# Five accelerated block pairs, instead of four, in both attention output projections: new piece layout, step schedule, neighbour-sum buffers and semaphore counts

A Trainium2 kernel in raw Bass, reviewed for correctness before it was run.

## The reference

~~~python
import jax, jax.numpy as jnp
from jax import lax
import numpy as np
D_MODEL = 2048
BATCH = 1
SEQ = 256
DEPTH = 2
HEAD_DIM = 128
N_SB_HEADS = D_MODEL // (2 * HEAD_DIM)
N_FOX_HEADS = D_MODEL // (2 * HEAD_DIM)
SB_WIDTH = N_SB_HEADS * HEAD_DIM
FOX_WIDTH = N_FOX_HEADS * HEAD_DIM
IN_WIDTH = 3 * SB_WIDTH + 3 * FOX_WIDTH + N_FOX_HEADS
N_MLA_HEADS = 16
Q_LORA_RANK = 512
KV_LORA_RANK = 512
QK_NOPE_DIM = 128
QK_ROPE_DIM = 64
QK_HEAD_DIM = QK_NOPE_DIM + QK_ROPE_DIM
V_HEAD_DIM = 128
DOWN_WIDTH = Q_LORA_RANK + KV_LORA_RANK + QK_ROPE_DIM
D_FF = 4 * D_MODEL
BLOCK_Q = 128
ROPE_THETA = 10000.0
EPS = 1e-6
FORGET_BIAS_CENTER = 3.0
N_EVEN = (DEPTH + 1) // 2
N_ODD = DEPTH // 2
kernel_name = "hybrid_stickbreak_fox_mla_sqrelu"
def rmsnorm(x, g):
    x32 = x.astype(jnp.float32)
    y = x32 * lax.rsqrt(jnp.mean(x32 * x32, axis=-1, keepdims=True) + EPS)
    return (y * g.astype(jnp.float32)).astype(x.dtype)
def to_heads(t, n_heads):
    b, s, _ = t.shape
    return t.reshape(b, s, n_heads, -1).transpose(0, 2, 1, 3)
def query_blocks(q):
    b, h, s, d = q.shape
    return q.reshape(b, h, s // BLOCK_Q, BLOCK_Q, d).transpose(2, 0, 1, 3, 4)
def merge_blocks(o):
    nb, b, h, bq, d = o.shape
    return o.transpose(1, 0, 3, 2, 4).reshape(b, nb * bq, h * d)
def stick_breaking_attention(q, k, v):
    s = q.shape[2]
    scale = q.shape[-1] ** -0.5
    key_pos = jnp.arange(s)
    def one_block(args):
        qb, q0 = args
        z = jnp.einsum('bhqd,bhkd->bhqk', qb, k,
                       preferred_element_type=jnp.float32) * scale
        q_pos = q0 + jnp.arange(BLOCK_Q)
        strict = key_pos[None, :] < q_pos[:, None]
        log_beta = jax.nn.log_sigmoid(z)
        log_one_minus = jnp.where(strict, jax.nn.log_sigmoid(-z), 0.0)
        suffix = lax.cumsum(log_one_minus, axis=3, reverse=True) - log_one_minus
        w = jnp.where(strict, jnp.exp(log_beta + suffix), 0.0)
        return jnp.einsum('bhqk,bhkd->bhqd', w.astype(v.dtype), v,
                          preferred_element_type=jnp.float32).astype(v.dtype)
    starts = jnp.arange(s // BLOCK_Q, dtype=jnp.int32) * BLOCK_Q
    return merge_blocks(lax.map(one_block, (query_blocks(q), starts)))
def causal_softmax_attention(q, k, v, log_decay_cum=None):
    s = q.shape[2]
    scale = q.shape[-1] ** -0.5
    key_pos = jnp.arange(s)
    def one_block(args):
        qb, q0 = args
        logits = jnp.einsum('bhqd,bhkd->bhqk', qb, k,
                            preferred_element_type=jnp.float32) * scale
        if log_decay_cum is not None:
            f_q = lax.dynamic_slice_in_dim(log_decay_cum, q0, BLOCK_Q, axis=2)
            logits = logits + f_q[..., :, None] - log_decay_cum[..., None, :]
        q_pos = q0 + jnp.arange(BLOCK_Q)
        causal = key_pos[None, :] <= q_pos[:, None]
        p = jax.nn.softmax(jnp.where(causal, logits, -jnp.inf), axis=-1)
        return jnp.einsum('bhqk,bhkd->bhqd', p.astype(v.dtype), v,
                          preferred_element_type=jnp.float32).astype(v.dtype)
    starts = jnp.arange(s // BLOCK_Q, dtype=jnp.int32) * BLOCK_Q
    return merge_blocks(lax.map(one_block, (query_blocks(q), starts)))
def apply_rope(t, positions):
    half = t.shape[-1] // 2
    inv_freq = ROPE_THETA ** (-jnp.arange(half, dtype=jnp.float32) / half)
    ang = positions.astype(jnp.float32)[:, None, :, None] * inv_freq
    cos, sin = jnp.cos(ang), jnp.sin(ang)
    t32 = t.astype(jnp.float32)
    t1, t2 = t32[..., :half], t32[..., half:]
    return jnp.concatenate([t1 * cos - t2 * sin, t2 * cos + t1 * sin], axis=-1).astype(t.dtype)
def sb_fox_mixer(h, w_in, b_f, fox_q_g, fox_k_g, w_o):
    proj = h @ w_in
    cuts = np.cumsum([SB_WIDTH] * 3 + [FOX_WIDTH] * 3)
    q_sb, k_sb, v_sb, q_fx, k_fx, v_fx, f_logit = jnp.split(proj, cuts, axis=-1)
    o_sb = stick_breaking_attention(to_heads(q_sb, N_SB_HEADS),
                                    to_heads(k_sb, N_SB_HEADS),
                                    to_heads(v_sb, N_SB_HEADS))
    log_f = jax.nn.log_sigmoid(f_logit.astype(jnp.float32) + b_f.astype(jnp.float32))
    log_f_cum = jnp.cumsum(log_f, axis=1).transpose(0, 2, 1)
    q_f = rmsnorm(to_heads(q_fx, N_FOX_HEADS), fox_q_g)
    k_f = rmsnorm(to_heads(k_fx, N_FOX_HEADS), fox_k_g)
    o_fx = causal_softmax_attention(q_f, k_f, to_heads(v_fx, N_FOX_HEADS), log_f_cum)
    return jnp.concatenate([o_sb, o_fx], axis=-1) @ w_o
def mla_mixer(h, positions, w_down, q_a_g, kv_a_g, w_uq, w_ukv, q_g, k_g, w_o):
    b, s, _ = h.shape
    down = h @ w_down
    c_q, c_kv, k_pe = jnp.split(down, [Q_LORA_RANK, Q_LORA_RANK + KV_LORA_RANK], axis=-1)
    c_q = rmsnorm(c_q, q_a_g)
    c_kv = rmsnorm(c_kv, kv_a_g)
    q = to_heads(c_q @ w_uq, N_MLA_HEADS)
    kv = to_heads(c_kv @ w_ukv, N_MLA_HEADS)
    k_nope, v = kv[..., :QK_NOPE_DIM], kv[..., QK_NOPE_DIM:]
    k_pe = jnp.broadcast_to(k_pe[:, None], (b, N_MLA_HEADS, s, QK_ROPE_DIM))
    k = jnp.concatenate([k_nope, k_pe], axis=-1)
    q = rmsnorm(q, q_g)
    k = rmsnorm(k, k_g)
    q = jnp.concatenate([q[..., :QK_NOPE_DIM], apply_rope(q[..., QK_NOPE_DIM:], positions)], axis=-1)
    k = jnp.concatenate([k[..., :QK_NOPE_DIM], apply_rope(k[..., QK_NOPE_DIM:], positions)], axis=-1)
    o = causal_softmax_attention(q, k, v)
    return o @ w_o
def squared_relu_mlp(h, w_up, w_down):
    a = jnp.square(jax.nn.relu(h @ w_up))
    return a @ w_down
def setup_inputs(seed: int = 0) -> dict:
    key = jax.random.key(seed)
    ks = jax.random.split(key, 24)
    def dense(k, shape, fan_in):
        return jax.random.normal(k, shape, jnp.float32) * (fan_in ** -0.5)
    def gain(k, shape):
        return 1.0 + 0.02 * jax.random.normal(k, shape, jnp.float32)
    x = jax.random.normal(ks[0], (BATCH, SEQ, D_MODEL), jnp.float32)
    offsets = jax.random.randint(ks[1], (BATCH, 1), 0, 2048, dtype=jnp.int32)
    positions = offsets + jnp.arange(SEQ, dtype=jnp.int32)[None, :]
    return {
        "x": x,
        "positions": positions,
        "ln_mix_g": gain(ks[2], (DEPTH, D_MODEL)),
        "ln_mlp_g": gain(ks[3], (DEPTH, D_MODEL)),
        "sf_w_in": dense(ks[4], (N_EVEN, D_MODEL, IN_WIDTH), D_MODEL),
        "sf_b_f": FORGET_BIAS_CENTER + 0.1 * jax.random.normal(ks[5], (N_EVEN, N_FOX_HEADS), jnp.float32),
        "fox_q_g": gain(ks[6], (N_EVEN, HEAD_DIM)),
        "fox_k_g": gain(ks[7], (N_EVEN, HEAD_DIM)),
        "sf_w_o": dense(ks[8], (N_EVEN, SB_WIDTH + FOX_WIDTH, D_MODEL), SB_WIDTH + FOX_WIDTH),
        "mla_w_down": dense(ks[9], (N_ODD, D_MODEL, DOWN_WIDTH), D_MODEL),
        "mla_q_a_g": gain(ks[10], (N_ODD, Q_LORA_RANK)),
        "mla_kv_a_g": gain(ks[11], (N_ODD, KV_LORA_RANK)),
        "mla_w_uq": dense(ks[12], (N_ODD, Q_LORA_RANK, N_MLA_HEADS * QK_HEAD_DIM), Q_LORA_RANK),
        "mla_w_ukv": dense(ks[13], (N_ODD, KV_LORA_RANK, N_MLA_HEADS * (QK_NOPE_DIM + V_HEAD_DIM)), KV_LORA_RANK),
        "mla_q_g": gain(ks[14], (N_ODD, QK_HEAD_DIM)),
        "mla_k_g": gain(ks[15], (N_ODD, QK_HEAD_DIM)),
        "mla_w_o": dense(ks[16], (N_ODD, N_MLA_HEADS * V_HEAD_DIM, D_MODEL), N_MLA_HEADS * V_HEAD_DIM),
        "mlp_w_up": dense(ks[17], (DEPTH, D_MODEL, D_FF), D_MODEL),
        "mlp_w_down": dense(ks[18], (DEPTH, D_FF, D_MODEL), D_FF),
    }
def reference(x, positions, ln_mix_g, ln_mlp_g, sf_w_in, sf_b_f, fox_q_g, fox_k_g, sf_w_o,
              mla_w_down, mla_q_a_g, mla_kv_a_g, mla_w_uq, mla_w_ukv, mla_q_g, mla_k_g,
              mla_w_o, mlp_w_up, mlp_w_down):
    for layer in range(DEPTH):
        i = layer // 2
        h = rmsnorm(x, ln_mix_g[layer])
        if layer % 2 == 0:
            x = x + sb_fox_mixer(h, sf_w_in[i], sf_b_f[i], fox_q_g[i], fox_k_g[i], sf_w_o[i])
        else:
            x = x + mla_mixer(h, positions, mla_w_down[i], mla_q_a_g[i], mla_kv_a_g[i],
                              mla_w_uq[i], mla_w_ukv[i], mla_q_g[i], mla_k_g[i], mla_w_o[i])
        h = rmsnorm(x, ln_mlp_g[layer])
        x = x + squared_relu_mlp(h, mlp_w_up[layer], mlp_w_down[layer])
    return x
_drawn_inputs = setup_inputs
def setup_inputs(seed=0):
    import zlib
    import numpy as np
    out = dict(_drawn_inputs(seed))
    spreads = {}
    factors = {'ln_mix_g': 3.981,
     'sf_b_f': 40.848,
     'fox_q_g': 8.0,
     'fox_k_g': 8.0,
     'mla_q_a_g': 8.0,
     'mla_kv_a_g': 8.0,
     'mla_q_g': 8.0,
     'mla_k_g': 8.0}
    for name, (base, spread) in spreads.items():
        noise = np.random.default_rng([zlib.crc32(name.encode()), seed]).standard_normal(out[name].shape)
        drawn = base * np.exp(spread * noise) if base else spread * noise
        out[name] = __import__('jax').numpy.asarray(drawn.astype(out[name].dtype))
    for name, factor in factors.items():
        out[name] = (out[name] * factor).astype(out[name].dtype)
    return out
~~~

## The kernel before

This version passed the check below.

Parts that the change does not touch are left out, as marked.

~~~python
from contextlib import ExitStack
import math
import numpy as np
import concourse.bass as bass
from concourse import mybir
F32 = mybir.dt.float32
F32R = mybir.dt.float32r
I32 = mybir.dt.int32
ALU = mybir.AluOpType
ACT = mybir.ActivationFunctionType
AX_X = mybir.AxisListType.X
P = 128
T = 256
TT = T // P
D = 2048
KT = D // P
HD = 128
NHG = 8
D_FF = 8192
NB = D_FF // D
RANK = 512
NOPE, ROPE = 128, 64
HALF = ROPE // 2
QKD = NOPE + ROPE
EPS = 1e-6
THETA = 10000.0
NEG = -1e30
SB_SCALE = HD ** -0.5
MLA_SCALE = QKD ** -0.5
N = 512
AHEAD = 4
SLOTS = 4
GROUPS = 4
CKV = (RANK + ROPE) // 2
def full(matrix, col, width=N, k_tiles=KT):
    return [(matrix, 4, 4 * P * l, col, width) for l in range(k_tiles // 4)]
def output_chunks(matrix):
    pairs = [load for both in zip(full(matrix, N), full(matrix, 2 * N)) for load in both]
    return [("o0", "cols", full(matrix, 0)), ("set", "set", pairs), ("o3", "cols", full(matrix, 3 * N))]
def plan_chunks():
    first = []
    for g in range(GROUPS):
        for j, what in enumerate("qkv"):
            col = (3 * (g // 2) + j) * NHG * HD + (g % 2) * N
            if what == "v" and g == 1:
                first.append(("v1a", "rows", full("w_in", col, N // 2)))
                first.append(("v1b", "rows", full("w_in_f", col + N // 2, N // 2 + NHG)))
            else:
                first.append((f"{what}{g}", "rows", full("w_in", col)))
    first += output_chunks("w_o")
    second = [("ckva", "rows", full("w_down", RANK, CKV)),
              ("ckvb", "rows", full("w_down", RANK + CKV, CKV)),
              ("cq", "rows", full("w_down", 0))]
    for g in range(8):
        second.append((f"ukv{g}", "rows", full("w_ukv", g * N, N, 4)))
        second.append((f"uq{g}", "rows", full("w_uq", g * 2 * QKD, 2 * QKD, 4)))
    return first, second + output_chunks("mla_w_o")
MIX0, MIX1 = plan_chunks()
FAST_QUADS = 0, 1, 3, 4, 6, 7
PLAIN_QUADS = 2, 5
OUT_FAST = 1, 3, 5, 7
OUT_PLAIN = 0, 2, 4, 6
OUT_SET = 4 * len(OUT_FAST) + 2 * len(OUT_PLAIN)
OUT_U = (2, 0, 3, 1), (1, 2, 3, 0)
U_BUFFER = 0, 1, 2, 3, 0, 1
BLOCK_PIECES = 32 + 8 + 4 * len(FAST_QUADS) + 2 * len(PLAIN_QUADS) + 8
def pieces_in(chunk):
    return OUT_SET if chunk[1] == "set" else 2 * len(chunk[2])
P_MIX0 = 0
P_MLP0 = sum(pieces_in(c) for c in MIX0)
P_MIX1 = P_MLP0 + NB * BLOCK_PIECES
P_MLP1 = P_MIX1 + sum(pieces_in(c) for c in MIX1)
P_END = P_MLP1 + NB * BLOCK_PIECES
L_MLP0 = sum(len(c[2]) for c in MIX0)
L_MIX1 = L_MLP0 + 32 * NB
L_MLP1 = L_MIX1 + sum(len(c[2]) for c in MIX1)
def block_base(layer, b0):
    return (P_MLP0, P_MLP1)[layer] + BLOCK_PIECES * b0
def block_load(layer, b0):
    return (L_MLP0, L_MLP1)[layer] + 32 * b0
def block_no(layer, b0):
    return (NB + 1) * layer + 1 + b0
def mixer_no(mixer):
    return (NB + 1) * mixer
def fast_before(no):
    return sum(len(OUT_FAST if i % (NB + 1) == 0 else FAST_QUADS) for i in range(no))
def out_quad(q):
    return sum(4 if p in OUT_FAST else 2 for p in range(q))
def pair_loads(layer, b0, l):
    first = block_load(layer, b0) + 20 + 2 * l
    return (first, first + 1) if first % SLOTS != SLOTS - 1 else (first + 1, first)
def block_plan(layer, b0):
    load = block_load(layer, b0)
    plan = [("raw", load + j // 2, j % 2) for j in range(40)]
    for q in range(8):
        one, two = pair_loads(layer, b0, q // 2)
        if q in FAST_QUADS:
            m = FAST_QUADS.index(q)
            plan += [("raw", one, q % 2), ("t13", m, 0), ("t24", m, 0), ("b22", two, q % 2)]
        else:
            plan += [("raw", one, q % 2), ("raw", two, q % 2)]
    return plan + [("raw", load + j // 2, j % 2) for j in range(56, 64)]
def summed_count(no, m):
    return 32 * (fast_before(no) // 2 + m // 2 + 1)
def stepped_count(no, m):
    return 2 * (fast_before(no) + m + 1)
def output_plan(load):
    plan = []
    for q in range(8):
        one, two = load + q // 2 * 2, load + q // 2 * 2 + 1
        plan += [("raw", one, q % 2)]
        if q in OUT_FAST:
            m = OUT_FAST.index(q)
            plan += [("t13", m, 0), ("t24", m, 0), ("b22", two, q % 2)]
        else:
            plan += [("raw", two, q % 2)]
    return plan
def quad_at(q):
    return 40 + sum(4 if p in FAST_QUADS else 2 for p in range(q))
def all_pieces():
    out, seen = {}, set()
    def put(n, kind, load, half, count=0):
        out[n] = (kind, load, half, kind in ("raw", "b22") and load not in seen, count)
        if kind in ("raw", "b22"):
            seen.add(load)
    def put_planned(n, no, plan):
        for i, (kind, load, half) in enumerate(plan):
            count = {"t13": summed_count(no, load), "t24": stepped_count(no, load)}.get(kind, 0)
            put(n + i, kind, load, half, count)
    for mixer, (chunks, n, load) in enumerate(((MIX0, P_MIX0, 0), (MIX1, P_MIX1, L_MIX1))):
        for chunk in chunks:
            if chunk[1] == "set":
                put_planned(n, mixer_no(mixer), output_plan(load))
            else:
                for j in range(2 * len(chunk[2])):
                    put(n + j, "raw", load + j // 2, j % 2)
            n += pieces_in(chunk)
            load += len(chunk[2])
    for layer in range(2):
        for b0 in range(NB):
            put_planned(block_base(layer, b0), block_no(layer, b0), block_plan(layer, b0))
    return out
PIECES = all_pieces()
LAST_OF = {PIECES[n][1]: n for n in sorted(PIECES) if PIECES[n][0] in ("raw", "b22")}
def pieces_of(chunks, start):
    out, n = {}, start
    for chunk in chunks:
        if chunk[1] != "set":
            for l, (_, kts, _, _, width) in enumerate(chunk[2]):
                out[n + 2 * l] = out[n + 2 * l + 1] = (kts // 2, width)
        n += pieces_in(chunk)
    return out
SHAPES = {**pieces_of(MIX0, P_MIX0), **pieces_of(MIX1, P_MIX1)}
# ... lines 154 to 161 left out
AT = AT0, AT1 = chunk_starts(MIX0, P_MIX0), chunk_starts(MIX1, P_MIX1)
ROWS0 = {c[0]: n for n, c in enumerate(x for x in MIX0 if x[1] == "rows")}
ROWS1 = {c[0]: n + len(ROWS0) for n, c in enumerate(x for x in MIX1 if x[1] == "rows")}
LATENT = {"ckva": (0, 0, CKV), "ckvb": (0, CKV, RANK - CKV), "cq": (1, 0, RANK)}
UP0, UP1 = 0, 4 * NB
ADDED_WO0, ADDED_MLP0, ADDED_WO1, ADDED_MLP1 = 0, 4, 4 + 4 * NB, 8 + 4 * NB
DOWN_BANK = (4, 6, 0, 2)
LAST_TURNS = tuple(quad_at(8) + j for j in (3, 5, 7))
LAST_TURN_BANK = 0, 4, 6
OUT_TURN_BANK = 2, 6, 2
GAIN_COL = (0, 32, 16, 48)
FIRST = KT // 2
HALVED = 3
NORM_ADDED = (0, ADDED_WO0, ADDED_MLP0 + 4 * (NB - 1), ADDED_WO1)
def rows_bank(no):
    return 2 * ((no if no < len(ROWS0) else no - len(ROWS0)) % 2)
def out_bank(c):
    return 2 * ((c + 1) % 2)
def up_set(c):
    return (c + 1) % 2
def plan_steps():
# ... lines 183 to 188 left out
    for g in range(GROUPS):
        for e in range(4 if g else 0):
            h = 4 * (g - 1) + e
            for what, j in (("scores", 0), ("probs", 2), ("out", 4)):
                at(in_group(g, 6 * e + j), (what, h))
        for t, p in enumerate((12, 14, 20, 22)):
            at(in_group(g, p), ("turn", 4 * g + t))
    o = AT0["o0"]
# ... lines 197 to 226 left out
    for g in range(6):
        b = [AT1[f"ukv{g + i}"] if g + i < 8 else AT1["o0"] + 4 * (g + i - 8) for i in range(4)]
        h = 16 + 2 * g
        at(b[2] + 1, ("scores", h))
        at(b[2] + 2, ("scores", h + 1))
        at(b[2] + 3, ("probs", h))
        at(b[3], ("out", h), ("probs", h + 1))
        at(b[3] + 1, ("out", h + 1))
    o = AT1["o0"]
    at(o, ("scores", 28), ("turn", 37))
    at(o + 1, ("turn", 38), ("scores", 29))
    at(o + 2, ("turn", 39), ("probs", 28))
    at(o + 3, ("out", 28), ("probs", 29), ("scores", 30))
    at(o + 4, ("out", 29), ("probs", 30), ("scores", 31))
    at(o + 5, ("probs", 31), ("out", 30), ("out", 31))
    for at_ in (AT0, AT1):
        first, start, end = at_["o0"], at_["set"], at_["o3"]
        if at_ is AT0:
            sums, hi, lo = (1, 2, 4, 5), (2, 3, 5, 6), (4, 7, 8, 13)
        else:
            sums, hi, lo = (2, 3, 4, 5), (3, 4, 5, 6), (7, 11, 16, 22)
        for m, n in enumerate((first + 6, start + 1, start + 7, start + 13)):
            at(n, ("weight_sums", m))
        for i in range(4):
            at(first + sums[i], ("tokens", i))
            at(first + hi[i], ("tokens_hi", i))
            at(first + lo[i], ("tokens_lo", i))
        at(start + out_quad(7) - 1, ("join", 3))
        at(start + out_quad(7), ("join", 0))
        for i, parts in enumerate(((1,), (2, 3), (4, 5), (6, 7), (8, 9), (10, 11), (12,))):
            at(end - 2 + i, *(("combine", part) for part in parts))
        for c in range(3):
            at(end + 3 + 2 * c, ("turn_x", c))
    for at_, chunks in ((AT0, MIX0), (AT1, MIX1)):
        for name, kind, loads in chunks:
            if name == "q0":
                pass
            elif kind == "rows":
                at(at_[name] + 2 * len(loads) - 1, ("rows", name))
    at(AT1["ukv0"] - 1, ("latent_squares", 1))
    at(AT1["o0"] - 1, ("squares", "uq7"))
    for n in (AT0["o0"] - 1, AT0["o0"] + 5, AT1["o0"] - 1, AT1["o0"] + 5):
# ... lines 269 to 280 left out
STEPS = plan_steps()
def steps_after(n):
    return STEPS.get(n, [])
def build(nc, x, positions, ln_mix_g, ln_mlp_g, sf_w_in, sf_b_f, fox_q_g, fox_k_g, sf_w_o,
# ... lines 285 to 288 left out
    with ExitStack() as ctx:
        def sb(name, shape, dt=F32):
            return ctx.enter_context(nc.sbuf_tensor(name, shape, dt))
        def sem(name):
            return ctx.enter_context(nc.semaphore(name))
        x_tok = sb("x_tok", [P, TT, D])
        with nc.sbuf_tensor("h_plain", [P, KT, 2, T], F32) as h_plain:
# ... lines 296 to 300 left out
        with nc.sbuf_tensor("sd_nat", [P, 4, 2, P], F32R) as sd_nat:
            pass
        nat = sb("nat", [P, 2, TT, N])
        with nc.sbuf_tensor("mix_r", [P, 8192], F32R) as mix_r:
            pass
        mix = sb("mix", [P, 8192])
        with nc.sbuf_tensor("heads_r", [P, 7, 3 * P], F32R) as heads_r:
            pass
        heads = sb("heads", [P, 7, 3 * P])
        with nc.sbuf_tensor("side_r", [P, 2, T], F32R) as side_r:
# ... lines 311 to 313 left out
        with nc.sbuf_tensor("sd_last", [P, 4, 2, P], F32R) as sd_last:
# ... lines 315 to 362 left out
        kpe_r = side[:, 1].rearrange("p (s n) -> p s n", s=TT)
        kpe_t = side[:, 2].rearrange("p (s n) -> p s n", s=TT)
        ang = heads[:, 2, 0:2 * TT * HALF].rearrange("p (w s n) -> p w s n", w=2, s=TT)
        trig_n = heads[:, 3, 0:TT * HALF].rearrange("p (s n) -> p s n", s=TT)
        trig = heads[:, 4, 0:2 * TT * HALF].rearrange("p (w s n) -> p w s n", w=2, s=TT)
        s_buf = nat[:, 0].rearrange("p s (k t) -> p (s k) t", t=T)
        y_buf = nat[:, 1].rearrange("p s (k t) -> p (s k) t", t=T)
        zm, e0, sp, w_t = (lambda b: heads[:, b], heads[:, 2], lambda b: heads[:, 3 + b], lambda b: heads[:, 5 + b])
        sp_hi, sp_lo = (lambda b: heads_r[:, 5 + b], lambda b: heads_r[:, 3 + b])
        heads_flat = heads[:].rearrange("p b n -> p (b n)")
        u_sum = [mix[:, 4096 + 1024 * i:5120 + 1024 * i].rearrange("p (i n) -> p i n", i=2) for i in range(4)]
        v_sum = [heads_flat[:, 1024 * i:1024 * (i + 1)].rearrange("p (i n) -> p i n", i=2) for i in range(2)]
        a_sum = heads_flat[:, 2048:2560].rearrange("p (i t) -> p i t", i=4)
        c_sum = mix[:, 6144:8192].rearrange("p (i n) -> p i n", i=4)
        def sd_of(i):
            return sd[:, i] if i < 4 else (sd_last, sd_nat)[i - 4][:]
        def out_sd(i):
            return h[:, 2 * i:2 * i + 2].rearrange("p k s t -> p (k s t)").rearrange("p (q s t) -> p q s t", q=4, s=2)
        out_y = h_plain[:, 8]
        out_sum = [h_plain[:, 9 + i].rearrange("p s t -> p (s t)").rearrange("p (i t) -> p i t", i=4) for i in range(4)]
        def out_on_pool(n):
            return 16 <= n < 30
        def latent_tile(k):
            return a[:, 12 + k] if k < 4 else h[:, k]
        psum = ctx.enter_context(nc.psum_tensor("psum", [P, 8, N], F32))
        SCORES, PROBS, OUT, TURN = psum[:, 4], psum[:, 5], psum[:, 6], psum[:, 7]
        X1, X2, X3, X4, X5, X6, X7, X8 = X = [psum[:, b] for b in (2, 6, 4, 7, 0, 5, 1, 3)]
        OUT_X = [psum[:, b] for b in (0, 6, 4, 5, 2, 7, 3, 1)]
        def turn_bank(t):
            return SCORES if t == 16 else TURN
        def head_bank(n):
            return TURN if n % 16 >= 12 and n % 2 else OUT
        raw_loaded = [sem(f"raw_loaded{i}") for i in range(SLOTS)]
        x_loaded = [sem(f"x_loaded{s}") for s in range(FIRST)]
        first_turned, first_hi, first_split = sem("first_turned"), sem("first_hi"), sem("first_split")
        first_loaded = [sem(f"first_loaded{i}") for i in range(HALVED)]
        gain0_loaded = sem("gain0_loaded")
        pos_loaded, gains_loaded, vecs_loaded = sem("pos_loaded"), sem("gains_loaded"), sem("vecs_loaded")
        hi_done, lo_done = sem("hi_done"), sem("lo_done")
        f_loaded = [sem(f"f_loaded{i}") for i in range(SLOTS)]
        pieces_used = sem("pieces_used")
# ... lines 404 to 434 left out
        u_loaded, u_summed = ([sem(f"{name}{i}") for i in range(2)] for name in ("u_loaded", "u_summed"))
        t_step, a_step, sd_hi, sd_ready = sem("t_step"), sem("a_step"), sem("sd_hi"), sem("sd_ready")
        joint_copied, combined = sem("joint_copied"), sem("combined")
        half_summed, x_half, out_stored = sem("half_summed"), sem("x_half"), sem("out_stored")
# ... lines 439 to 441 left out
        def raw_piece(n):
# ... lines 443 to 447 left out
            if kind[0] == "t":
                if kind == "t13":
                    mixer = next((i for i, p in enumerate((P_MLP0, P_MLP1)) if AT[i]["set"] <= n < p), None)
                    pair = u_sum[(U_BUFFER if mixer is None else OUT_U[mixer])[load]]
                else:
                    pair = v_sum[load % 2]
# ... lines 454 to 463 left out
        def _(sp_):
            def free_slot(load, extra=0):
                if load >= SLOTS:
                    sp_.wait_ge(lo_done, LAST_OF[load - SLOTS] + 1 + extra)
                    if not isinstance(extra, int):
                        sp_.nop()
# ... lines 470 to 518 left out
            def mlp(layer):
                for b0 in range(NB):
                    mlp_block(layer, b0)
            def load_x(s):
# ... lines 523 to 529 left out
            mlp(1)
            final = ADDED_MLP1 + 4 * (NB - 1)
            for c in range(3):
                cols = slice(c * N, (c + 1) * N)
# ... lines 534 to 542 left out
        def _(pool):
            made = [0]
            def own(ins):
                made[0] += 1
                ins.then_inc(const_step, 1)
                pool.wait_ge(const_step, made[0])
            own(pool.memset(ident[:], 0.0))
            pool.affine_select(out=ident[:], in_=ident[:], compare_op=ALU.not_equal, fill=1.0, base=0,
# ... lines 551 to 558 left out
            for c in (0, 2 * P):
                pool.affine_select(out=sb_mask[:, c:c + P], in_=sb_mask[:, c:c + P], compare_op=ALU.is_gt,
                                   fill=NEG, base=0, pattern=[[1, P]], channel_multiplier=-1)
                last = pool.affine_select(out=sm_mask[:, c:c + P], in_=sm_mask[:, c:c + P], compare_op=ALU.is_ge,
                                          fill=NEG, base=0, pattern=[[-1, P]], channel_multiplier=1)
            last.then_inc(consts, 1)
            pool.wait_ge(consts, 2)
            pool.tensor_copy(ones_r, ones)
            pool.tensor_copy(ge_r, tri_ge).then_inc(consts, 1)
            def blocks(w, row, q):
                first, second = (slice(row + (2 * q + k) * P, row + (2 * q + k + 1) * P) for k in range(2))
                return w[first, N:2 * N], w[first, 2 * N:3 * N], w[second, 2 * N:3 * N]
            def u_blocks(layer, b0, m):
                return blocks(mlp_w_down[layer], b0 * D, FAST_QUADS[m])
            def fetch_u(u, which, b):
                pool.dma_start(u[:, 0], b[0]).then_inc(u_loaded[which], 16)
                pool.dma_start(u[:, 1], b[2]).then_inc(u_loaded[which], 16)
            def out_load(mixer, m):
                fetch_u(u_sum[OUT_U[mixer][m]], m % 2, blocks((sf_w_o, mla_w_o)[mixer][0], 0, OUT_FAST[m]))
            def out_add(mixer, m):
                count = summed_count(mixer_no(mixer), m)
                pool.wait_ge(u_loaded[m % 2], count)
                u = u_sum[OUT_U[mixer][m]]
                _, b12, _ = blocks((sf_w_o, mla_w_o)[mixer][0], 0, OUT_FAST[m])
                for i in range(2):
                    pool.dma_start(u[:, i], b12, accum_op=ALU.add).then_inc(u_summed[m % 2], 16)
            pool.wait_ge(cum_ready, 1)
            for n in range(NHG):
                if n >= 2:
                    pool.wait_ge(scores_done, NHG + n - 1)
                if n == 6:
                    pool.wait_ge(squared, 4)
                    out_load(0, 0)
                pool.tensor_scalar(side_r[:, n % 2], cum_j, pick[:, n:n + 1], None, ALU.mult).then_inc(decay_ready, 1)
            pool.wait_ge(out_done, 12)
            out_load(0, 1)
            out_add(0, 0)
            out_add(0, 1)
            pool.wait_ge(decay_ready, NHG)
            pool.wait_ge(scores_done, 16)
            out_load(0, 2)
            pool.wait_ge(out_done, 16)
            out_load(0, 3)
            out_add(0, 2)
            out_add(0, 3)
            def u_load(layer, b0, m):
                base = block_base(layer, b0)
                if m >= 4:
                    pool.wait_ge(lo_done, base + quad_at(FAST_QUADS[m - 4]) + 2)
                elif b0 == 0:
                    pool.wait_ge(lo_done, base + 8)
                elif m < 2:
                    pool.wait_ge(lo_done, base - BLOCK_PIECES + quad_at(FAST_QUADS[m + 4]) + 2)
                else:
                    pool.wait_ge(x_added, (ADDED_MLP0, ADDED_MLP1)[layer] + 4 * (b0 - 1) + 3)
                u = u_sum[U_BUFFER[m]]
                fetch_u(u, m % 2, u_blocks(layer, b0, m))
            def u_add(layer, b0, m):
                pool.wait_ge(u_loaded[m % 2], summed_count(block_no(layer, b0), m))
                u = u_sum[U_BUFFER[m]]
                _, b12, _ = u_blocks(layer, b0, m)
                for i in range(2):
                    pool.dma_start(u[:, i], b12, accum_op=ALU.add).then_inc(u_summed[m % 2], 16)
            def neighbour_sums(layer):
                for b0 in range(NB):
                    for m in (0, 2, 4):
                        u_load(layer, b0, m)
# ... lines 626 to 659 left out
                pool.wait_ge(q_roped, g + 1)
                if g >= 2:
                    split_out(16 + 2 * (g - 2))
                    split_out(16 + 2 * (g - 2) + 1)
            pool.wait_ge(out_done, 28)
            out_load(1, 0)
            pool.wait_ge(turned, 39)
            out_load(1, 1)
            split_out(28)
            out_add(1, 0)
            split_out(29)
            out_add(1, 1)
            pool.wait_ge(turned, 40)
            out_load(1, 2)
            pool.wait_ge(out_done, 32)
            out_load(1, 3)
            out_add(1, 2)
            out_add(1, 3)
            neighbour_sums(1)
        @block.scalar
        def _(act):
            own_steps = [0]
            def own(ins):
                own_steps[0] += 1
                ins.then_inc(act_step, 1)
                act.wait_ge(act_step, own_steps[0])
            def split_hi(n):
                kind, load, half, first, count = PIECES[n]
                if load < HALVED and kind == "raw":
                    act.wait_ge((raw_loaded if half else first_loaded)[load], 16)
                elif first:
                    act.wait_ge(raw_loaded[load % SLOTS], 16 * (load // SLOTS + 1))
                    if AT0["v1b"] <= n < AT0["q2"]:
                        act.wait_ge(f_loaded[load % SLOTS], 16)
                elif count:
                    act.wait_ge(u_summed[load % 2] if kind == "t13" else t_step, count)
                if n >= SLOTS:
# ... lines 697 to 773 left out
            def wide_rows(name, last_piece, no):
                act.wait_ge(pieces_used, last_piece + 1)
                act.wait_ge(r_ready, 1 + (no >= len(ROWS0)))
                banks = [psum[:, rows_bank(no) + tt] for tt in range(TT)]
                if name[:3] == "ukv":
# ... lines 779 to 868 left out
            def out_tokens_hi(mixer, i):
                made = fast_before(mixer_no(mixer)) + i
                act.wait_ge(a_step, 4 * made + 4)
                nc.scalar.copy(out_sd(i)[:, :, 0], out_sum[i]).then_inc(sd_hi, 1)
            def join(mixer, slot, n):
                act.wait_ge(pieces_used, n + 1)
                act.wait_ge(lo_done, AT[mixer]["set"] + out_quad(OUT_FAST[2]) + 2)
                nc.scalar.copy(c_sum[:, slot], OUT_X[0 if slot == 0 else 7]).then_inc(joint_copied, 1)
            def run_mixer(mixer, chunks, start, rows_no, norm):
# ... lines 878 to 924 left out
            def token_sums_hi(no, i):
                act.wait_ge(a_step, 4 * (fast_before(no) + i) + 4)
                nc.scalar.copy(sd_of(i)[:, :, 0], a_sum).then_inc(sd_hi, 1)
            def mlp_block(layer, b0):
# ... lines 929 to 941 left out
                for j in range(32, BLOCK_PIECES):
# ... lines 943 to 946 left out
                    for at, slot, bank in ((quad_at(7) - 1, 3, X8), (quad_at(7), 0, X1)):
                        if j == at:
                            act.wait_ge(pieces_used, base + at + 1)
                            act.wait_ge(lo_done, base + quad_at(FAST_QUADS[3]) + 2)
                            nc.scalar.copy(c_sum[:, slot], bank).then_inc(joint_copied, 1)
                    if layer == 0 and b0 == NB - 1 and j in LAST_TURNS:
# ... lines 953 to 961 left out
        def _(dve):
# ... lines 963 to 968 left out
            def split_lo(n):
                dve.wait_ge(hi_done, n + 1)
                v.tensor_tensor(half_piece(n, 1), raw_piece(n), half_piece(n, 0).bitcast(F32), ALU.subtract)\
                 .then_inc(lo_done, 1)
            stats = [0]
            def power(m, inv_count):
# ... lines 975 to 1167 left out
                if n < NHG:
                    b = n % 2
                    dve.wait_ge(probs_turned, n + 1)
                    v.tensor_tensor(zm(b), zm(b), PROBS[:, 0:3 * P], ALU.subtract).then_inc(probs_read, 1)
            def head_out(n):
                if not out_on_pool(n):
                    dve.wait_ge(out_hi, n + 1 if n < 16 else n - 13)
                    if n == 30:
                        dve.wait_ge(out_ready, 30)
                    v.tensor_tensor(a[:, n % KT, 1], head_bank(n)[:, 0:T], a[:, n % KT, 0].bitcast(F32), ALU.subtract)\
                     .then_inc(out_ready, 1)
            def out_weight_sums(mixer, m):
                no, q = mixer_no(mixer), OUT_FAST[m]
                one = (L_MLP0, L_MLP1)[mixer] - 12 + q // 2 * 2
                half_sums(one, q % 2, u_sum[OUT_U[mixer][m]], no, m)
            def out_tokens(mixer, i):
                made = fast_before(mixer_no(mixer)) + i
                k0 = 2 * OUT_FAST[i]
                if i == 0:
                    dve.wait_ge(pieces_used, AT[mixer]["o0"])
                dve.wait_ge(out_ready, 16 * mixer + k0 + 2)
                own(v.tensor_tensor(out_y, a[:, k0:k0 + 2, 0].bitcast(F32), a[:, k0:k0 + 2, 1].bitcast(F32), ALU.add))
                four_sums(out_sum[i], out_y, made)
            def out_tokens_lo(mixer, i):
                dve.wait_ge(sd_hi, fast_before(mixer_no(mixer)) + i + 1)
                v.tensor_tensor(out_sd(i)[:, :, 1], out_sum[i], out_sd(i)[:, :, 0].bitcast(F32), ALU.subtract)\
                 .then_inc(sd_ready, 1)
            def run_mixer(mixer, chunks, start, rows_no, norm):
                n = start
                for name, kind, loads in chunks:
                    for j in range(pieces_in((name, kind, loads))):
                        fill = any(what == "scores" for what, _ in steps_after(n))
                        if kind == "cols" and j == 2 * len(loads) - 1:
                            c = int(name[1])
                            dve.wait_ge(pieces_used, n + 1)
                            for tt in range(TT):
                                xc = x_tok[:, tt, c * N:(c + 1) * N]
# ... lines 1205 to 1209 left out
                        for what, arg in steps:
# ... lines 1211 to 1230 left out
                            elif what == "combine":
                                combine(mixer_no(mixer), arg, AT[mixer]["set"] + out_quad(7), OUT_X, plain_add)
                            elif what == "first_x":
                                first_x(arg)
# ... lines 1235 to 1259 left out
            def weight_sums(layer, b0, m):
                q = FAST_QUADS[m]
                one, _ = pair_loads(layer, b0, q // 2)
                half_sums(one, q % 2, u_sum[U_BUFFER[m]], block_no(layer, b0), m)
# ... lines 1264 to 1271 left out
            def token_sums(no, i):
                made = fast_before(no) + i
                if made:
                    dve.wait_ge(sd_ready, made)
                k0 = 2 * (FAST_QUADS[i] % 2)
                four_sums(a_sum, y_buf[:, k0:k0 + 2], made)
            def four_sums(sums, y, made):
                y11, y21, y12, y22 = (y[:, k, tt * P:(tt + 1) * P] for k in range(2) for tt in range(TT))
                v.tensor_tensor(sums[:, 0], y21, y22, ALU.subtract).then_inc(a_step, 1)
                v.tensor_tensor(sums[:, 2], y21, y11, ALU.subtract).then_inc(a_step, 1)
                dve.wait_ge(a_step, 4 * made + 1)
                v.tensor_tensor(sums[:, 1], y11, sums[:, 0], ALU.subtract).then_inc(a_step, 1)
                dve.wait_ge(a_step, 4 * made + 3)
                v.tensor_tensor(sums[:, 3], y12, sums[:, 1], ALU.subtract).then_inc(a_step, 1)
            def token_sums_lo(no, i):
                dve.wait_ge(sd_hi, fast_before(no) + i + 1)
                v.tensor_tensor(sd_of(i)[:, :, 1], a_sum, sd_of(i)[:, :, 0].bitcast(F32), ALU.subtract)                 .then_inc(sd_ready, 1)
            def add_x(tt, c, src):
# ... lines 1290 to 1332 left out
            def mlp_block(layer, b0):
                base, no = block_base(layer, b0), block_no(layer, b0)
                up0 = (UP0, UP1)[layer] + 4 * b0
                for c in range(4):
# ... lines 1337 to 1358 left out
                    token_sums(no, c + 1 if c else 0)
                sums = {34: 0, 37: 1, quad_at(2) - 3: 2, quad_at(3) - 1: 3, quad_at(5) - 2: 4, quad_at(6) - 1: 5}
                end = quad_at(8)
                joined = {end - 2: (1,), end - 1: (2, 3), end: (4, 5), end + 1: (6, 7), end + 2: (8, 9),
                          end + 3: (10, 11), end + 4: (12,)}
                ends = {39: 0, BLOCK_PIECES - 1: 3}
                for j in range(32, BLOCK_PIECES):
                    if j in ends:
                        c = ends[j]
                        final = layer == 1 and b0 == NB - 1 and c == 3
                        for tt in range(TT):
                            if final and tt == 0:
# ... lines 1371 to 1382 left out
                    if j == 35:
                        token_sums_lo(no, 5)
                    if j in sums:
                        weight_sums(layer, b0, sums[j])
                    for step in joined.get(j, ()):
# ... lines 1388 to 1400 left out
        def _(pe):
# ... lines 1402 to 1428 left out
            def first_piece(bank0):
# ... lines 1430 to 1437 left out
                for k in range(2):
                    for tt in range(TT):
                        mm(psum[:, bank0 + tt], h[:, k, 1, tt * P:(tt + 1) * P], hi[:, k], start=False, stop=False)
                pe.wait_ge(lo_done, 1)
                for k in range(2):
                    for tt in range(TT):
# ... lines 1444 to 1488 left out
            def other_gains():
                pe.wait_ge(gains_loaded, 16 * len(gain_rows))
                pe.wait_ge(first_split, FIRST)
                nc.tensor.transpose(psum[:, 7, 0:44], gain_in[1], ident[0:44, 0:44]).then_inc(gains_turned, 1)
# ... lines 1493 to 1602 left out
            def out_fast(mixer, n, q, added):
                first, last, i = q == OUT_FAST[0], q == OUT_FAST[-1], OUT_FAST.index(q)
                pe.wait_ge(sd_ready, fast_before(mixer_no(mixer)) + i + 1)
                s1, s2, s3, s4 = (tuple(out_sd(i)[:, j, s] for s in range(2)) for j in range(4))
                X1, X2, X3, X4, X5, X6, X7, _ = OUT_X
                begun = X2, X3, X4
                for i, parts in enumerate((((X1, tokens(2 * q, 0), 0), (X2, tokens(2 * q + 1, 0), 1)),
                                           ((X5, s1, 0), (X7, s3, 1)),
                                           ((X6, s2, 0), (X4, tokens(2 * q + 1, 1), 1)),
                                           ((X3, s4, 0),))):
                    pe.wait_ge(lo_done, n + i + 1)
                    if first and i == 1:
                        pe.wait_ge(x_added, added)
# ... lines 1616 to 1619 left out
            def out_plain(n, q):
                first, last = q == OUT_PLAIN[0], q == OUT_PLAIN[-1]
                _, X2, X3, X4, _, _, _, X8 = OUT_X
                for i, banks in enumerate(((X2, X4), (X3, X8))):
                    pe.wait_ge(lo_done, n + i + 1)
                    for half in range(2):
                        for tt in range(TT):
# ... lines 1627 to 1638 left out
            def run_mixer(mixer, chunks, start, rows_no, splits0, heads0, norm):
                n = start
                for name, kind, loads in chunks:
# ... lines 1642 to 1659 left out
                    else:
                        c = int(name[1])
                        if c == 0:
                            pe.wait_ge(rows_read, (len(ROWS0) if heads0 == 0 else len(ROWS0) + len(ROWS1)) - 1)
                        else:
                            pe.wait_ge(joint_copied, 2 * mixer_no(mixer) + 2)
                    for j in range(count):
                        kts, _ = shape_of(n)
                        if n == 0:
# ... lines 1669 to 1671 left out
                            continue
                        pe.wait_ge(lo_done, n + 1)
                        if kind == "cols":
                            if c == 0:
# ... lines 1676 to 1713 left out
            def fast_quad(n, q, added):
# ... lines 1715 to 1717 left out
                for i, parts in enumerate((((X1, tokens(2 * q, 0), 0), (X2, tokens(2 * q + 1, 0), 1)),
                                           ((X5, s1, 0), (X7, s3, 1)),
                                           ((X6, s2, 0), (X4, tokens(2 * q + 1, 1), 1)),
                                           ((X3, s4, 0),))):
                    pe.wait_ge(lo_done, n + i + 1)
                    if first and i == 2:
                        pe.wait_ge(x_added, added)
# ... lines 1725 to 1727 left out
            def plain_quad(n, q):
                first, last = q == PLAIN_QUADS[0], q == PLAIN_QUADS[-1]
                for i, banks in enumerate(((X2, X4), (X3, X8))):
                    pe.wait_ge(lo_done, n + i + 1)
                    for half in range(2):
                        for tt in range(TT):
# ... lines 1734 to 1736 left out
            def mlp_block(layer, b0):
# ... lines 1738 to 1741 left out
                for c in range(4):
# ... lines 1743 to 1746 left out
                    for j in range(8):
                        n = base + 8 * c + j
                        pe.wait_ge(lo_done, n + 1)
                        if b0 == 0 and c == 0:
                            pe.wait_ge(split_done, splits0 - 4 + max(2, j // 2 + 1))
# ... lines 1752 to 1756 left out
                for c in (0, 3):
                    if c == 0:
                        pe.wait_ge(cols_read, up0 + 3)
                    else:
                        pe.wait_ge(cols_read, up0 + 4)
                        for q in range(8):
                            if q in FAST_QUADS:
                                pe.wait_ge(sd_ready, fast_before(no) + FAST_QUADS.index(q) + 1)
                                fast_quad(base + quad_at(q), q, added0 + 1)
                            else:
                                plain_quad(base + quad_at(q), q)
                        pe.wait_ge(joint_copied, 2 * no + 2)
                    for j in range(8):
                        n = base + (32, quad_at(8))[c == 3] + j
                        pe.wait_ge(lo_done, n + 1)
                        if c == 0:
                            pe.wait_ge(split_done, splits0 + j // 2 + 1)
# ... lines 1774 to 1792 left out
_INS = ["x", "positions", "ln_mix_g", "ln_mlp_g", "sf_w_in", "sf_b_f", "fox_q_g", "fox_k_g", "sf_w_o",
        "mla_w_down", "mla_q_a_g", "mla_kv_a_g", "mla_w_uq", "mla_w_ukv", "mla_q_g", "mla_k_g",
        "mla_w_o", "mlp_w_up", "mlp_w_down"]
def kernel(**inputs):
# ... lines 1797 to 1802 left out
    for name in _INS:
        arr = _np.ascontiguousarray(inputs[name])
        arrays[f"in_{name}"] = arr
        args.append(nc.dram_tensor(f"in_{name}", arr.shape, _mybir.dt.from_np(arr.dtype), kind="ExternalInput").ap())
    out = nc.dram_tensor("out_x", (1, T, D), F32, kind="ExternalOutput").ap()
# ... lines 1808 to 1811 left out
~~~

## The change

The middle columns of each attention output projection are computed in eight k-tile pairs, some of them with the seven-product block scheme that the MLP down projection already uses. The change moves from four fast pairs to five (1, 3, 4, 6, 7), leaving three plain ones (0, 2, 5). The fifth pair borrows a neighbour-sum buffer that an earlier pair has finished with, and its token sums take the remaining tiles of `h`. Counts on the two parity semaphores are recomputed because the mixers now have three even and two odd fast pairs.

~~~diff
--- before.py
+++ after.py
@@ -57,12 +57,13 @@
     return first, second + output_chunks("mla_w_o")
 MIX0, MIX1 = plan_chunks()
 FAST_QUADS = 0, 1, 3, 4, 6, 7
 PLAIN_QUADS = 2, 5
-OUT_FAST = 1, 3, 5, 7
-OUT_PLAIN = 0, 2, 4, 6
+OUT_FAST = 1, 3, 4, 6, 7
+OUT_PLAIN = 0, 2, 5
 OUT_SET = 4 * len(OUT_FAST) + 2 * len(OUT_PLAIN)
-OUT_U = (2, 0, 3, 1), (1, 2, 3, 0)
+OUT_U = (2, 0, 3, 1, 0), (1, 2, 3, 0, 1)
+OUT_U_SHARED = 1, 0
 U_BUFFER = 0, 1, 2, 3, 0, 1
 BLOCK_PIECES = 32 + 8 + 4 * len(FAST_QUADS) + 2 * len(PLAIN_QUADS) + 8
 def pieces_in(chunk):
     return OUT_SET if chunk[1] == "set" else 2 * len(chunk[2])
@@ -100,9 +101,10 @@
         else:
             plan += [("raw", one, q % 2), ("raw", two, q % 2)]
     return plan + [("raw", load + j // 2, j % 2) for j in range(56, 64)]
 def summed_count(no, m):
-    return 32 * (fast_before(no) // 2 + m // 2 + 1)
+    of_kind = [len((OUT_FAST if i % (NB + 1) == 0 else FAST_QUADS)[m % 2::2]) for i in range(no)]
+    return 32 * (sum(of_kind) + m // 2 + 1)
 def stepped_count(no, m):
     return 2 * (fast_before(no) + m + 1)
 def output_plan(load):
     plan = []
@@ -241,14 +243,14 @@
     at(o + 5, ("probs", 31), ("out", 30), ("out", 31))
     for at_ in (AT0, AT1):
         first, start, end = at_["o0"], at_["set"], at_["o3"]
         if at_ is AT0:
-            sums, hi, lo = (1, 2, 4, 5), (2, 3, 5, 6), (4, 7, 8, 13)
+            sums, hi, lo = (1, 2, 4, 5, 7), (2, 3, 5, 6, 8), (4, 7, 8, 13, 18)
         else:
-            sums, hi, lo = (2, 3, 4, 5), (3, 4, 5, 6), (7, 11, 16, 22)
-        for m, n in enumerate((first + 6, start + 1, start + 7, start + 13)):
+            sums, hi, lo = (2, 3, 4, 5, 7), (3, 4, 5, 6, 8), (6, 9, 13, 18, 22)
+        for m, n in enumerate((first + 6, start + 1, start + 6, start + 12, start + 16)):
             at(n, ("weight_sums", m))
-        for i in range(4):
+        for i in range(len(OUT_FAST)):
             at(first + sums[i], ("tokens", i))
             at(first + hi[i], ("tokens_hi", i))
             at(first + lo[i], ("tokens_lo", i))
         at(start + out_quad(7) - 1, ("join", 3))
@@ -377,10 +379,10 @@
         def sd_of(i):
             return sd[:, i] if i < 4 else (sd_last, sd_nat)[i - 4][:]
         def out_sd(i):
             return h[:, 2 * i:2 * i + 2].rearrange("p k s t -> p (k s t)").rearrange("p (q s t) -> p q s t", q=4, s=2)
-        out_y = h_plain[:, 8]
-        out_sum = [h_plain[:, 9 + i].rearrange("p s t -> p (s t)").rearrange("p (i t) -> p i t", i=4) for i in range(4)]
+        out_y = h_plain[:, 10]
+        out_sum = [h_plain[:, 11 + i].rearrange("p s t -> p (s t)").rearrange("p (i t) -> p i t", i=4) for i in range(5)]
         def out_on_pool(n):
             return 16 <= n < 30
         def latent_tile(k):
             return a[:, 12 + k] if k < 4 else h[:, k]
@@ -573,8 +575,10 @@
             def fetch_u(u, which, b):
                 pool.dma_start(u[:, 0], b[0]).then_inc(u_loaded[which], 16)
                 pool.dma_start(u[:, 1], b[2]).then_inc(u_loaded[which], 16)
             def out_load(mixer, m):
+                if m == 4:
+                    pool.wait_ge(lo_done, AT[mixer]["set"] + out_quad(OUT_FAST[OUT_U_SHARED[mixer]]) + 2)
                 fetch_u(u_sum[OUT_U[mixer][m]], m % 2, blocks((sf_w_o, mla_w_o)[mixer][0], 0, OUT_FAST[m]))
             def out_add(mixer, m):
                 count = summed_count(mixer_no(mixer), m)
                 pool.wait_ge(u_loaded[m % 2], count)
@@ -600,8 +604,10 @@
             pool.wait_ge(out_done, 16)
             out_load(0, 3)
             out_add(0, 2)
             out_add(0, 3)
+            out_load(0, 4)
+            out_add(0, 4)
             def u_load(layer, b0, m):
                 base = block_base(layer, b0)
                 if m >= 4:
                     pool.wait_ge(lo_done, base + quad_at(FAST_QUADS[m - 4]) + 2)
@@ -674,8 +680,10 @@
             pool.wait_ge(out_done, 32)
             out_load(1, 3)
             out_add(1, 2)
             out_add(1, 3)
+            out_load(1, 4)
+            out_add(1, 4)
             neighbour_sums(1)
         @block.scalar
         def _(act):
             own_steps = [0]
@@ -1182,9 +1190,11 @@
                 half_sums(one, q % 2, u_sum[OUT_U[mixer][m]], no, m)
             def out_tokens(mixer, i):
                 made = fast_before(mixer_no(mixer)) + i
                 k0 = 2 * OUT_FAST[i]
-                if i == 0:
+                if i:
+                    dve.wait_ge(a_step, 4 * made)
+                else:
                     dve.wait_ge(pieces_used, AT[mixer]["o0"])
                 dve.wait_ge(out_ready, 16 * mixer + k0 + 2)
                 own(v.tensor_tensor(out_y, a[:, k0:k0 + 2, 0].bitcast(F32), a[:, k0:k0 + 2, 1].bitcast(F32), ALU.add))
                 four_sums(out_sum[i], out_y, made)
~~~

## The check

The check is the build for the chip, then a run in the instruction-level simulator with its race detector on. The run must end, and the outputs must be finite and agree with the reference within bounds. The ways it can end:

A. it passes
B. a data race: two accesses to the same memory (SBUF, PSUM or DRAM) that nothing orders, a PSUM bank conflict among them
C. a semaphore race: a wait that different increments can meet, or an increment or clear that is not ordered with a wait and can change what the wait sees
D. deadlock or hang: instructions wait on each other for ever, whether the build finds the cycle, the simulator stops, or the run times out
E. NaN or inf turns up in an output or on the way
F. wrong values: finite, but they differ from the reference by more than the check allows
G. a read of memory that was never written or still holds another tile's data, or an access out of bounds
H. the build refuses the kernel: no space, an operand or instruction that the hardware rules do not allow, or a check of the builder such as low-precision accumulation
I. the chip stops the program with an error

## The review, before the run

**New layout.** `OUT_SET` is 4·5+2·3 = 26. `out_quad` gives 0, 2, 6, 8, 12, 16, 18, 22. The t13 pieces sit at set+3, 9, 13, 19, 23 and the t24 pieces at set+4, 10, 14, 20, 24.

**Reused neighbour-sum buffer.**
- Mixer 0 puts m=4 in `u_sum[0]`, last used by m=1. The Pool waits for `lo_done` ≥ set+8+2, which covers that t13 at set+9.
- Mixer 1 puts m=4 in `u_sum[1]`, used by m=0. The wait is set+2+2, which covers set+3.
- The weight sums of the earlier owner run on DVE before that, and `split_lo` waits for `hi_done`, so ACT's read is covered too.
- The next writer is `u_load(layer, 0, ·)`, which waits for `base + 8`, after every mixer piece.

**Parity counts.** Each fast pair adds 32 to `u_loaded[m % 2]` and 32 to `u_summed[m % 2]`. For block 1, m=0, the new `summed_count` gives 32·(3+1) = 128, which is 96 from the mixer plus 32. Odd gives 32·(2+1) = 96, which is 64+32. The old `fast_before(no) // 2` would have been wrong with five; the new form is exact. `stepped_count` is not split by parity and stays right.

**`u_summed[0]`, m=2 against m=4, mixer 1.** The m=4 accumulates can be issued before DVE's m=2 wait after set+6. This is the same pattern as m=0/m=2 in the mixers of the passing version. The MLP does it too: m=4 is released at `quad_at(0)+2` = 42, while DVE waits for m=2 at 45. It adds no new kind of hazard.

**`v_sum[m % 2]`.** The rewrites come at set+6, 12, 16. The previous t24 readers are at set+4, 10, 14, and DVE has split those pieces already. Each sum also precedes its own t24.

**Raw slots.** The last pieces of the eight set loads are set+2, 5, 8, 11, 16, 17, 22, 25. The sums for m=2 (load 4) at set+6 need load 0 released at set+2. The sums for m=3 and m=4 (load 6) at set+12 and set+16 need load 2 released at set+8. Each sum runs before its slot is released. Load 5 is now first touched by a `b22` piece; `put` marks `first` for that kind, so ACT waits.

**Token sums.**
- `out_sd(0..4)` takes h tiles 0–9, `out_y` tile 10 and `out_sum` tiles 11–15: exactly 16, no overlap.
- The first write waits for `pieces_used` ≥ `AT[mixer]["o0"]`, so the projections' reads of `h` are over.
- `out_y` is rewritten only after `a_step` ≥ 4·made, which equals the increments already issued. That closes the reuse and cannot hang.

**Heads ready in time.** The needs are 4, 8, 10, 14, 16 heads at o0+1, 2, 4, 5, 7 in mixer 0. The old code already needed all 16 at o0+5. In mixer 1, 30 heads are needed at o0+5, where `("out", 30)` and `("out", 31)` were placed earlier in the same list, and 32 at o0+7.

**Hi/lo order.** `tokens_hi` 4 comes on ACT after o0+8, with its sums on DVE at o0+7. The lo steps reach set+10 (mixer 0) and set+14 (mixer 1), before PE needs them at set+22. No cycle appears.

**Joins.** X8 ends with plain pair 5 at set+17; join 3 waits past set+21. X1 ends at set+22, the join 0 point. `lo_done` ≥ set+14 frees `u_sum[3]`, the m=2 buffer, under `c_sum` slot 3. Slot 0 lies in `u_sum[2]`, free after set+3 or set+9. Combine keeps its distance from pair 7.

**PSUM starts.** Pair 0 is still the first plain and pair 1 the first fast, with pair 7 last, so the start flags and the `begun` set keep their meaning.

**Numerics.** The MLP already runs six such pairs of eight; five here add little error.

**Least trust.** `h` tiles 13–15 are newly scratch while heads 28–31 are still in progress. Hidden code could alias them, but nothing shown does. The piece base also moves by 2 modulo 4, which matters only if hidden code assumed alignment.

A 80%, B 7%, C 3%, D 4%, E 1%, F 3%, G 1%, H 1%, I 0%

Forecast: A

## The result

The version passed the check.

## An earlier try

An earlier version of this change failed with a data race:

~~~text
RaceCondition: Single-core race (core 0)
WRITE(h_plain) without proper synchronization with prior op READ(h_plain) which is DVE instruction #366, but this WRITE is only synchronized with DVE instructions through #365.
Prior Instruction I-5315 : DVE TensorTensor wait:S[a_step]>=11 out=[dt.float32@h_plain_set+7040:[[8192, 128], [1, 128]]] in=[dt.float32@h_plain_set+5376:[[8192, 128], [1, 128]], dt.float32@h_plain_set+6784:[[8192, 128], [1, 128]]] op=AluOpType.subtract  update:S[a_step]++1
Current Instruction I-5321 : DVE TensorTensor wait:S[out_ready]>=14 out=[dt.float32@h_plain_set+5120:[[8192, 128], [1, 512]]] in=[dt.float32@a_set+6144:[[8192, 128], [512, 2], [1, 256]], dt.float32@a_set+6400:[[8192, 128], [512, 2], [1, 256]]] op=AluOpType.add  update:S[dve_step]++1
~~~

From that version to this one:

~~~diff
--- before.py
+++ after.py
@@ -1185,19 +1185,21 @@
                     v.tensor_tensor(a[:, n % KT, 1], head_bank(n)[:, 0:T], a[:, n % KT, 0].bitcast(F32), ALU.subtract)\
                      .then_inc(out_ready, 1)
             def out_weight_sums(mixer, m):
                 no, q = mixer_no(mixer), OUT_FAST[m]
                 one = (L_MLP0, L_MLP1)[mixer] - 12 + q // 2 * 2
                 half_sums(one, q % 2, u_sum[OUT_U[mixer][m]], no, m)
             def out_tokens(mixer, i):
                 made = fast_before(mixer_no(mixer)) + i
                 k0 = 2 * OUT_FAST[i]
-                if i == 0:
+                if i:
+                    dve.wait_ge(a_step, 4 * made)
+                else:
                     dve.wait_ge(pieces_used, AT[mixer]["o0"])
                 dve.wait_ge(out_ready, 16 * mixer + k0 + 2)
                 own(v.tensor_tensor(out_y, a[:, k0:k0 + 2, 0].bitcast(F32), a[:, k0:k0 + 2, 1].bitcast(F32), ALU.add))
                 four_sums(out_sum[i], out_y, made)
             def out_tokens_lo(mixer, i):
                 dve.wait_ge(sd_hi, fast_before(mixer_no(mixer)) + i + 1)
                 v.tensor_tensor(out_sd(i)[:, :, 1], out_sum[i], out_sd(i)[:, :, 0].bitcast(F32), ALU.subtract)\
                  .then_inc(sd_ready, 1)
             def run_mixer(mixer, chunks, start, rows_no, norm):
~~~

## Which parts matter

Each of these was run through the same check:

- the change without its part at lines 577 to 577 (from `fetch_u(u_sum[OUT_U[mixer][m]], m % 2, blocks((sf_w_o, mla_w_o)[mixer]`) of the kernel before: failed with a data race ("RaceCondition: Single-core race (core 0) / READ(mix) without proper synchronization with prior op WRITE(mix) that updates u_summed0 to 96, but this READ only waited on u_summed0 >= 32. The prior op is SDMA packets on SWDGE queue 0 (qPoolDynamic) engines 0,1,2,3,4,5,6,7,8,9,10,11,12,13,14,15 (#19 on engine 0). / Prior Instruction I-895 :  PL DMACopy out=[dt.float32@mix_set+4608:[[8192, 128], [1, 512]]] in=[dt.float32@in_sf_w_o_set+3671040:[[2048, 128], [1, 512]]] queue=qPoolDynamic mode=Copy oob_is_err=True cce_op=AluOpType.add single_packet=False ant_dge")
- the change without its part at lines 678 to 1186 (from `neighbour_sums(1)`) of the kernel before: failed with a data race ("RaceCondition: Single-core race (core 0) / WRITE(h_plain) without proper synchronization with prior op READ(h_plain) which is DVE instruction #366, but this WRITE is only synchronized with DVE instructions through #365. / Prior Instruction I-5309 : DVE TensorTensor wait:S[a_step]>=11 out=[dt.float32@h_plain_set+7040:[[8192, 128], [1, 128]]] in=[dt.float32@h_plain_set+5376:[[8192, 128], [1, 128]], dt.float32@h_plain_set+6784:[[8192, 128], [1, 128]]] op=AluOpType.subtract  update:S[a_step]++1")

## Why

**Rewriting `out_y`.** All five fast pairs build their token sum in the one tile `out_y = h_plain[:, 10]`, and `four_sums` then reads it. The last read is `sums[:, 3] = y12 - sums[:, 1]`. Inside `four_sums` the highest wait is `a_step` ≥ `4 * made + 3`, which does not cover that last subtract.

The new line `dve.wait_ge(a_step, 4 * made)` covers it. With `made` = 3 it asks for 12, which is every increment of pairs i = 0, 1 and 2. The Vector engine has already issued those increments in its own order, so the wait cannot hang.

The earlier try decides this place. Its prior read waits for `a_step` ≥ 11, which is 4·2+3, so it belongs to i = 2 in mixer 0. It reads `h_plain` at +5376, the second half of tile 10. The racing write waits for `out_ready` ≥ 14, so `k0` is 12 and i is 3. The write was ordered only through instruction #365, one short.

The kernel before passed without such a wait. Its fourth pair had `k0` = 14 and asked for `out_ready` ≥ 16. The new list asks for 14 at the same step, o0+5. Probably the older wait was met only by a head's Vector instruction that came after the reads, and the new value lost that cover. The head schedule that would confirm this is left out.

**The shared neighbour-sum buffer.** In mixer 0 the fifth pair loads into `u_sum[0]`, which pair m=1 still needs for its t13 piece at set+9. Under `if m == 4` the Pool waits for `lo_done` ≥ set + `out_quad(3)` + 2 = set+10, which covers that piece. In mixer 1 the buffer is `u_sum[1]`, owned by m=0, and the wait is set+4, which covers set+3.

The run without this wait failed with a race. The earlier write went to `mix` +4608, the second half of `u_sum[0]`. Its source offset 3671040 is row 1792, column 1024, the b12 block of q = 7, so it is m=4 in mixer 0. The reader had waited only for `u_summed0` ≥ 32. The text is cut before naming that reader; it fits a read by pair m=1.

**Counts by parity.** A mixer now has three even and two odd fast pairs. `summed_count` therefore adds up `[m % 2::2]` slices. For block 1, m=0 it gives 32·(3+1) = 128. The old formula would give 32·(5//2+1) = 96, which the mixer's own increments already meet, so the wait would no longer guard the block's sum. For block 6, m=1 the old formula gives 576 where the true count is 544. Neither slip was run.

**Tiles of `h`.** `out_sd(0..4)` takes tiles 0 to 9, `out_y` tile 10 and `out_sum` tiles 11 to 15, sixteen in all. Leaving `out_y` at tile 8 would have put it inside `out_sd(4)` (not run).

**Joins.** The copies into `c_sum` wait for `lo_done` ≥ set+14. By then the t13 pieces of the pairs in `u_sum[2]` and `u_sum[3]` are split. The fifth pair uses buffers 0 or 1, outside `c_sum`.

**What stays open.** The second left-out part gives the race of the earlier try with instruction numbers lower by six. That fits the removal of the mixer 1 calls for m=4 as well, so it does not test those calls alone. The step schedule and `summed_count` were never run without their change. The runs without the `a_step` wait were reported first at i = 3 of mixer 0; what ordered i = 1 and i = 2 is not visible.

## On a chip

ACT waits for m=2's t13 piece on `u_summed[0]`, which the accumulates of m=4 also raise, and in mixer 1 those may be issued once `lo_done` has reached set+4 and the loads of m=4 have landed. The Trainium skill's page "DMA: Bandwidth & Descriptors" reports that on trn2 a later DMA's early engine completions can fill a shared semaphore's count before the earlier DMA has landed. The same page says that an increment lands only after every earlier write from its SDMA engine, and the Pool issues the accumulates of m=2 before the loads of m=4, so the wait on those loads may already close this gap. The simulator raised nothing here, and no run on a chip is shown.

## The review in hindsight

The forecast was right. Two steps decided it, and the runs bear both out. On tiles, "`out_y` is rewritten only after `a_step` ≥ 4·made, which equals the increments already issued" names the ordering whose absence made the earlier try race. On buffers, "The Pool waits for `lo_done` ≥ set+8+2, which covers that t13 at set+9" names the wait whose removal made the run fail. The parity arithmetic (128 and 96 against `fast_before(no) // 2`) is also correct.

The ranking was not wrong. "Least trust" went to `h` tiles 13–15 and to alignment in unseen code, and the shown failures, in the reuse of tile 10 and of `u_sum[0]`, belong to versions without waits that the review had checked. It did write "The old code already needed all 16 at o0+5" without asking what else that stricter `out_ready` wait might have ordered. Comparing 16 with the new 14 at that step might have shown why the `a_step` line came with this change.

The remark on `u_summed[0]` rests on likeness to the passing version rather than on a count.

## What to carry to other kernels

When a list of work items changes, look at every wait whose value comes from that list: a wait that becomes weaker may have been the only thing ordering an unrelated scratch buffer. A scratch tile rewritten on the same engine needs a wait or an explicit drain that covers its last reader, because waits between the steps of that reader can stop one instruction short. When an extra item borrows a buffer, make its loader wait for the piece that last reads the earlier owner's data.
